# A change to a kernel

A Trainium2 kernel in Tile. Each change is traced through the code before it is run; then its result is given, and at the end why.

## The inputs

From the reference program:

~~~python
D_MODEL = 1024
BATCH = 1
SEQ = 512
DEPTH = 2
N_MEM = 256
N_MIXERS = 2
N_A = (DEPTH + 1) // 2
N_B = DEPTH // 2
MIX_WIDTH = D_MODEL
MEM_HEADS = 4
MEM_HEAD_DIM = MIX_WIDTH // 4 // MEM_HEADS
MEM_WIDTH = MEM_HEADS * MEM_HEAD_DIM
MIXER_WIDTH = MIX_WIDTH - MEM_WIDTH
GLA_HEADS = 4
GLA_DV = MIXER_WIDTH // GLA_HEADS
GLA_DK = GLA_DV // 2
GLA_HK = GLA_HEADS * GLA_DK
GLA_GATE_RANK = 16
GLA_GATE_TAU = 16.0
GLA_CHUNK = 64
GLA_IN = 2 * GLA_HK + MIXER_WIDTH + GLA_GATE_RANK + MEM_WIDTH + MIX_WIDTH
DIL_GROUPS = ((128, 1), (512, 4), (2048, 16))
DIL_HEADS = 6
DIL_HEAD_DIM = MIXER_WIDTH // DIL_HEADS
DIL_IN = len(DIL_GROUPS) * 3 * MIXER_WIDTH + MEM_WIDTH + MIX_WIDTH
ROPE_THETA = 500000.0
ROPE_DIM = DIL_HEAD_DIM // 4
NORM_EPS = 1e-6
CTX_LEN = 256
GRID_W = 64
HG_WIDTH = D_MODEL // 2
HG_DIM = 128
HG_HEADS = HG_WIDTH // HG_DIM
CHUNK = 64
DA_WIDTH = D_MODEL // 4
DA_HEADS = 4
DA_V = DA_WIDTH // DA_HEADS
DA_QK = DA_V // 2
Q_BLOCK = 128
FT_GROUPS = 4
def setup_inputs(seed=0):
    out = dict(first_inputs(seed))
    for name, value in second_inputs(seed + 1).items():
        if name != "x":
            out[name + "_2"] = value
    return out
def setup_inputs(seed=0):
    import zlib
    import numpy as np
    out = dict(_drawn_inputs(seed))
    spreads = {}
    factors = {'mem_norm_w': 8.0,
     'norm_w': 2.813,
     'b_gate': 2.694,
     'gla_norm_w': 5.505,
     'norm_g_2': 3.02,
     'hg_lb_logits_2': 8.0,
     'hg_onorm_2': 8.0,
     'da_subln_2': 8.0}
    for name, (base, spread) in spreads.items():
        noise = np.random.default_rng([zlib.crc32(name.encode()), seed]).standard_normal(out[name].shape)
        drawn = base * np.exp(spread * noise) if base else spread * noise
        out[name] = __import__('jax').numpy.asarray(drawn.astype(out[name].dtype))
    for name, factor in factors.items():
        out[name] = (out[name] * factor).astype(out[name].dtype)
    return out
~~~

## The kernel

This version passes the check below. Parts that the changes do not touch are left out, as marked.

~~~python
import math
from contextlib import ExitStack
import numpy as np
import concourse.bass as bass
import concourse.tile as tile
from concourse import mybir
F32 = mybir.dt.float32
F32R = mybir.dt.float32r
U8 = mybir.dt.uint8
BF16 = mybir.dt.bfloat16
AF = mybir.ActivationFunctionType
ALU = mybir.AluOpType
# ... lines 13 to 16 left out
T = 512
CT = 256
# ... lines 19 to 118 left out
def constants():
# ... lines 120 to 155 left out
    lo = np.zeros((128, 5, 32), np.float32)
# ... lines 157 to 181 left out
    for _ in g:
# ... lines 183 to 189 left out
class Filler:
# ... lines 191 to 203 left out
    def drain(self):
        while self.gens:
            drain(self.gens.pop(0))
class Builder:
    def __init__(self, tc, A, out, dbg=None):
        self.tc, self.nc, self.A, self.out = tc, tc.nc, A, out
# ... lines 210 to 216 left out
    def t(self, pool, shape, dt=F32, tag=None, bufs=None):
        self.n += 1
        if pool is getattr(self, "ps", None):
            bufs = self.psb[tag]
        kw = {} if bufs is None else {"bufs": bufs}
        return pool.tile(list(shape), dt, name=f"{tag}_{self.n}", tag=tag, **kw)
    def wsplit(self, src, shape, hp=3000, whl=None, mirror=None):
# ... lines 224 to 226 left out
        with self.tc.high_priority(offset=hp):
            raw = self.t(self.wraw, [128, 1024], F32, "raw")
# ... lines 229 to 237 left out
            lo = self.t(whl, [128, 1024], F32R, "lo")
# ... lines 239 to 258 left out
    def mm_a(self, *a):
        drain(self.mm_a_g(*a))
# ... lines 261 to 299 left out
    def norm_pre(self, pool, x, bufs=2):
# ... lines 301 to 304 left out
    def norm_post(self, pool, xn, a, b, dst, sl, phases=None):
        nc = self.nc
        dh, dl = dst
        for kk in range(2):
            ps = self.t(self.ps, [128, 4, 128], F32, "tp")
            hf = self.t(pool, [128, 4, 128], F32, "hf", bufs=2)
# ... lines 311 to 331 left out
    def norm_tile(self, pool, x, a, b, dst, c, bufs=2):
# ... lines 333 to 337 left out
    def h_tiles(self, pool, ctx=False):
# ... lines 339 to 343 left out
    def mod_steps(self, p, todo, bufs):
# ... lines 345 to 347 left out
        for l, r in todo:
            nv = 2 if l == 0 or r < 2 else 1
            gate = r in (2, 5)
            md = self.t(p, [128, 2, 8], F32, "grow", 1) if gate else self.mod[l][{0: 0, 1: 1, 3: 2, 4: 3}[r]]
            for k in range(8):
                with self.tc.high_priority(offset=1000):
                    raw = self.t(p, [128, 1024], F32, "bgraw", bufs)
# ... lines 355 to 383 left out
        for _ in range(n):
# ... lines 385 to 393 left out
    def pool(self, ctx, name, bufs=1, **kw):
        return ctx.enter_context(self.tc.tile_pool(name=name, bufs=bufs, reuse_waits="tile", **kw))
    def prologue(self, ctx):
        nc, A = self.nc, self.A
        c = self.const = self.pool(ctx, "const")
        self.wraw = self.pool(ctx, "wraw", 2)
# ... lines 400 to 411 left out
        nc, A, c = self.nc, self.A, self.const
# ... lines 413 to 429 left out
        with self.tc.high_priority(offset=2000):
# ... lines 431 to 461 left out
        with self.tc.high_priority(offset=2000):
# ... lines 463 to 474 left out
    def split_into(self, src, h, l):
        return (self.nc.scalar.activation(out=h, in_=src, func=AF.Copy),
                self.nc.vector.tensor_tensor(out=l, in0=src, in1=h.bitcast(F32), op=ALU.subtract))
# ... lines 478 to 492 left out
    def out_dense(self, l, toks, part, half0, pre, post):
        nc = self.nc
        with self.tc.tile_pool(name=self.uid("wo"), bufs=1, reuse_waits="tile") as wp:
# ... lines 496 to 506 left out
            for c, st in toks:
                wait.append((c, half(1, st)))
                if late:
                    post(*late.pop(0))
                if len(wait) > 1:
                    i, ps = wait.pop(0)
                    late.append((i, pre(i, ps)))
            i, ps = wait.pop()
# ... lines 515 to 520 left out
        nc, A = self.nc, self.A
# ... lines 522 to 534 left out
    def mem_stages(self, p, kv, qm, os, cols, done):
# ... lines 536 to 538 left out
        def front(it):
            _, t, h = it
# ... lines 541 to 556 left out
        def back(it):
            _, t, h = it
# ... lines 559 to 576 left out
    def gate(self, os, st, half, c, th=None, o=False):
        if th is not None:
            st[half, c] = th
        if o:
            st[half, c, "o"] = True
        if (half, c) in st and (half, c, "o") in st:
            d = os[c][:, 512 * half:512 * half + 512]
            self.nc.vector.tensor_tensor(out=d, in0=d, in1=st.pop((half, c)), op=ALU.mult)
# ... lines 585 to 593 left out
    def features(self, src, dst, c):
        nc = self.nc
        for kk in range(2):
# ... lines 597 to 600 left out
            hi, lo = [q[:, 4 * kk:4 * kk + 4, 128 * c:128 * c + 128] for q in dst]
            nc.scalar.activation(out=hi, in_=ps, func=AF.Copy, scale=0.5)
            nc.vector.scalar_tensor_tensor(lo, ps, 0.5, hi.bitcast(F32), ALU.mult, ALU.subtract)
    def w_out(self, w, brT, res, rows, pre, post, fill, cols):
        nc = self.nc
        xs = [self.load_x(res, rows(c), 0, "res") for c in range(4)]
        with self.tc.tile_pool(name=self.uid("wo"), bufs=4, reuse_waits="tile") as wp:
# ... lines 608 to 623 left out
    def gla_layer(self, hp, kvp, res, before):
        nc, tc, A = self.nc, self.tc, self.A
        ctx = ExitStack()
# ... lines 627 to 629 left out
        with tc.high_priority(offset=20000):
# ... lines 631 to 634 left out
        hT = self.h_tiles(hp)
# ... lines 636 to 651 left out
        with tc.high_priority(offset=10000), tc.manual_schedule(engines={mybir.EngineType.DVE, mybir.EngineType.Activation}):
# ... lines 653 to 662 left out
        ms = [self.load_x(np_, A["mem"], i, "x0", 4) for i in range(2)]
# ... lines 664 to 700 left out
        def decay():
            ts = []
            for c in range(3):
                ps = self.t(self.ps, [128, 512], F32, "at")
                nc.tensor.matmul(ps, lhsT=wgu[:, 128 * c:128 * c + 128], rhs=gl, start=True, stop=True)
                t1, t2, t3 = [self.t(e, [128, 512], F32, f"t{i}", bufs=3) for i in (1, 2, 3)]
# ... lines 707 to 755 left out
        for _ in decay():
# ... lines 757 to 762 left out
        for _ in pipe([("m", t, h) for t in range(2) for h in range(4)],
                      *self.mem_stages(l, self.kv[0], qm, os, lambda c: slice(128 * c, 128 * c + 128), lambda c: None)):
# ... lines 765 to 771 left out
        def scan():
            S = None
            for tt in range(4):
# ... lines 775 to 804 left out
                for h2 in range(2):
                    ps = self.t(self.ps, [128, 512], F32, "at")
                    for j in range(2):
# ... lines 808 to 810 left out
                        nc.tensor.matmul(d, lhsT=at[:, h], rhs=vt[:, tt, 192 * h:192 * h + 192], start=True, stop=not inter,
                                         skip_group_check=True)
                        for c in inter:
                            nc.tensor.matmul(d[64 * c:64 * c + 64], lhsT=qh[:, h, 128 * tt + 64 * c:128 * tt + 64 * c + 64],
# ... lines 815 to 824 left out
                for half in range(2):
                    self.gate(os, st, half, tt, o=True)
        fill = Filler(self.gates_g(l2, A["wa_g"], toks, os, st, 6))
        for _ in scan():
# ... lines 829 to 831 left out
        for tt in range(4):
            self.features(os[tt], brT, tt)
        ctx.close()
        before()
        return brT
    def dil_values(self, vp, hT, hh, vs):
        nc, A = self.nc, self.A
        v = vs[hh] = [self.t(vp[0], [128, 4, 384], F32, "v0", 1)]
        def v12(p, ps):
            nc.scalar.copy(v[1][:, p], ps[:, :384])
            nc.vector.tensor_copy(v[2][:, p, :128], ps[:, 384:])
        d = self.t(self.dr, [4, 4, 32, 384], F32, "v0d")
        def v0(r, ps):
            y = self.t(vp[0], [128, 384], F32, "v0y", 2)
            nc.scalar.copy(y, ps)
            for b in range(4):
                nc.sync.dma_start(d[b, r], y[32 * b:32 * b + 32])
        yield from self.dense_b_g([(A["wb_v0"][hh, i], (2, 384)) for i in range(4)], self.phase_tiles(hT), v0)
# ... lines 850 to 852 left out
        yield from self.dense_b_g([(A["wb_v1"][hh, i], (2, 512)) for i in range(4)], self.phase_tiles(hT), v12)
        yield from self.dense_b_g([(A["wb_v2"][hh, i], (4, 256)) for i in range(2)], self.phase_tiles(hT),
                                  lambda p, ps: nc.scalar.copy(v[2][:, p, 128:], ps))
    def first_units(self, hT, st):
        mm = self.nc.tensor.matmul
        def part(sl):
            n = 4 * (sl.stop - sl.start)
            xh, xl = [x.rearrange("p k (r m) -> p k r m", r=4)[:, :, :, sl] for x in hT]
            for u in range(2):
# ... lines 862 to 865 left out
                for i, (w, x) in enumerate(((wh, xh), (wh, xl), (wl, xh))):
# ... lines 867 to 872 left out
    def phase_tiles(self, xT):
        return self.tok_tiles([(xT, 0, T)])
    def dil_layer(self, hp, hT, vp, vs, first, fill, res, before):
        nc, tc, A = self.nc, self.tc, self.A
        ctx = ExitStack()
        l = self.pool(ctx, "dil")
# ... lines 879 to 882 left out
        os = [self.t(res, [128, 1024], F32, "res") for _ in range(4)]
# ... lines 884 to 886 left out
        seg = [(hT, 0, T)]
        qk = {}
        def rope_fn(dst, q):
            def fn(ps, o, n):
# ... lines 891 to 895 left out
                else:
                    nc.scalar.copy(dst, ps)
# ... lines 898 to 905 left out
        def head(h):
            qk[h] = []
            for g in range(3):
                q = self.t(l, [128, 512], F32, f"q{g}", 2)
                if h == g == 0:
                    k = kp[0]
                    for u, f in enumerate((rope_fn(q, True), rope_fn(k[:, :, 32:], False))):
                        f(first[u][0], 0, T)
                    qk[h].append((q, k))
# ... lines 915 to 922 left out
                qk[h].append((q, k))
# ... lines 924 to 946 left out
        def back(it):
            h, p = it
            pT, den = st.pop(it)
# ... lines 950 to 960 left out
            if h == 3:
                self.gate(os, gs, 0, p, o=True)
# ... lines 963 to 965 left out
        kinds = {"d": (front, mid, back),
                 "m": self.mem_stages(l, self.kv[1], qm, os, lambda p: slice(128 * p, 128 * p + 128),
                                      lambda p: self.gate(os, gs, 1, p, o=True))}
# ... lines 969 to 972 left out
        for hh in range(2):
# ... lines 974 to 977 left out
            for i in range(len(seq) + 2):
                if i < len(seq):
                    it = seq[i]
                    if it[1] == 0 and it[0] != "m":
                        h = it[0]
                        fill.drain()
                        if h < 5:
                            fill.gens.append(head(h + 1))
                            cols = DIL_COLS[1 if h == 2 else 0]
                        else:
                            fill.gens += [self.dense_s_g(A["wb_a"][36 + j], seg, qmfn(j)) for j in range(2)]
                            fill.gens.append(self.gates_g(l, A["wb_g"], self.phase_tiles(hT), os, gs, 4))
# ... lines 990 to 997 left out
            if hh == 0:
                drain(self.dil_values(vp, hT, 1, vs))
# ... lines 1000 to 1002 left out
        ctx.close()
# ... lines 1004 to 1010 left out
    def segs(self, hT, hc, ctx_on=True):
        s = [(hT, 0, T)]
        if hc is not None and ctx_on:
            s.append((hc, T, CT))
        return s
    def dense_s_g(self, src, segs, fn):
        w = self.wsplit(src, (KT, 128))
        for xT, o, n in segs:
            ps = self.t(self.ps, [128, 512], F32, "acc")
# ... lines 1020 to 1022 left out
    def dense_b_g(self, us, toks, fn):
        us = [self.wsplit(*u) for u in us]
        n = us[0][0].shape[-1]
        for c, st in toks:
            ps = self.t(self.ps, [128, 512], F32, "acc")
# ... lines 1028 to 1030 left out
    def tok_tiles(self, segs):
        r = []
        for xT, o, n in segs:
            for i in range(n // 128):
                sl = slice(128 * i, 128 * i + 128)
                r.append((o // 128 + i, lambda k, xT=xT, sl=sl: (xT[0][:, k, sl], xT[1][:, k, sl])))
        return r
    def hgrn_dense(self, p, l, h, segs_q, segs, W, st):
        nc, wi = self.nc, W
        N = T + CT
        F = self.t(p, [128, 2, N], F32, "F", 3)
        q = self.t(p, [128, N], F32, "q", 2)
        st[h] = F, q
        def gate(slot, d):
            def fn(ps, o, n):
                f = F[:, slot, o:o + n]
                nc.scalar.activation(out=f, in_=ps, func=AF.Tanh, scale=0.5)
                if l == 0:
                    nc.scalar.activation(out=f, in_=f, func=AF.Copy, scale=0.5, bias=0.5)
                else:
                    nc.scalar.activation(out=f, in_=f, func=AF.Identity, scale=self.fc[:, 0, d, h:h + 1],
                                         bias=self.fc[:, 1, d, h:h + 1])
            return fn
# ... lines 1054 to 1058 left out
        yield from self.dense_s_g(wi[3 * h + 1], segs, gate(1, 0))
        yield from self.dense_s_g(wi[3 * h + 2], segs, gate(0, 1))
    def hgrn_chain(self, p, sp, l, h, vt, oh, NQ, F, q):
        nc = self.nc
        N = T + CT
# ... lines 1064 to 1070 left out
        ksum = self.t(p, [128, N], F32, "w3", NW)
        nc.gpsimd.tensor_tensor(out=ksum[:, :NQ], in0=K2[:, 0, :NQ], in1=K2[:, 1, :NQ], op=ALU.add)
        def other_half(lev):
            B = 2 << lev
            KM = self.t(p, [128, N], F32, "w3", NW)
            nc.scalar.copy(KM[:, :NQ], ap3(K2, 0, [[B, NQ // B], [N + B // 2, 2], [1, B // 2]]))
# ... lines 1077 to 1087 left out
        nc.scalar.copy(SL[:, :nch].rearrange("p c j -> p (c j)"), ps[:, :32 * nch])
        yield
        for lev in range(7):
            B = 2 << lev
# ... lines 1092 to 1107 left out
            elif B == 64:
                nc.scalar.copy(ST[:, :nch].rearrange("p c j -> p (c j)"), ps[:, :NQ])
                for j in range(4):
                    sl = slice(32 * j, 32 * j + 32)
                    nc.scalar.copy(ST[sl, :nch, sl], SL[sl, :nch])
# ... lines 1113 to 1121 left out
            fa = ap3(F, 0, [[N, 2], [B, N // B]])
            nc.vector.tensor_tensor(out=fa, in0=fa, in1=ap3(F, hb, [[N, 2], [B, N // B]]), op=ALU.mult)
# ... lines 1124 to 1126 left out
        for d, order in enumerate(orders):
# ... lines 1128 to 1130 left out
            kt = self.t(p, [128, N], F32, "w3", NW).rearrange("p (c j) -> p c j", j=128)
            for lo_, hi_ in (((0, 3), (4, 6)) if d == 0 else ((1, 6),)):
                nc.scalar.copy(kt[:, lo_:hi_].rearrange("p c j -> p (c j)"), pt[:, 128 * lo_:128 * hi_])
            kts.append(kt)
        yield
        for d, order in enumerate(orders):
# ... lines 1137 to 1141 left out
            for i, c in enumerate(order[:-1]):
                Sn = self.t(sp, [128, 128], F32, "S", 10)
                if S is None:
                    nc.scalar.copy(Sn, ps[:, 128 * c:128 * c + 128])
# ... lines 1146 to 1152 left out
        for c in range(nch):
            o = po[:, 128 * c:128 * c + 128]
            mms = [(ST[:, c], vt[:, c, 128 * h:128 * h + 128])]
            if c in Sd[0]:
                mms.append((Q2[:, 1, 128 * c:128 * c + 128], Sd[0][c]))
            if c in Sd[1]:
                mms.append((Q2[:, 0, 128 * c:128 * c + 128], Sd[1][c]))
            for i, (a, b) in enumerate(mms):
                nc.tensor.matmul(o, lhsT=a, rhs=b, start=(i == 0), stop=(i == len(mms) - 1))
        sq = self.t(p, [128, N], F32, "w3", NW)
# ... lines 1163 to 1169 left out
    def diff_prep(self, p, W, segs, nq, j):
        nc = self.nc
        N = T + CT
        shuf = [16 * (i // 16) + (i % 16 + 8) % 16 for i in range(32)]
        self.qk = getattr(self, "qk", {})
        for nm, ui, sg in (("q", j, segs[:1] if nq == T else segs), ("k", 2 + j, segs)):
            yh = self.t(p, [128, N], F32R, "yh", 2)
            yl = self.t(p, [128, N], F32R, "yl", 2)
            def split(src, o, n, yh=yh, yl=yl, sc=-(32 ** -0.5) if nm == "q" else None):
                if sc is None:
                    self.split_into(src, yh[:, o:o + n], yl[:, o:o + n])
                else:
                    nc.scalar.activation(out=yh[:, o:o + n], in_=src, func=AF.Copy, scale=sc)
                    nc.vector.scalar_tensor_tensor(yl[:, o:o + n], src, sc, yh[:, o:o + n].bitcast(F32), ALU.mult, ALU.subtract)
            def fn(ps, o, n, split=split):
                with self.tc.high_priority(offset=PREP_HP):
# ... lines 1186 to 1196 left out
            parts = (yh, yh, yl, yl) if nm == "q" else (yh, yl, yh, yl)
            if j == 0:
                self.qk[j, nm] = parts
# ... lines 1200 to 1202 left out
            for m in range(4):
                for i, y in enumerate(parts):
                    nc.gpsimd.dma_start(d[m, i, :, :n], y[32 * m:32 * m + 32, :n].bitcast(F32))
    def diff_stack(self, p, h, nq):
        N = T + CT
        maps = [[], []]
        for nm, n in (("q", nq), ("k", N)):
            for m in range(2):
                t = self.t(p, [128, N], F32R, nm.upper() + "S", 4)
                src, o = self.qk[h // 2, nm], 2 * (h % 2) + m
                if h < 2:
                    eng = self.nc.scalar if h == 0 and nm == "k" else self.nc.gpsimd
                    for i, y in enumerate(src):
# ... lines 1216 to 1218 left out
                maps[m].append(t)
        return maps
    def diff_front(self, p, l, maps, c):
        nc = self.nc
        N = T + CT
        k0 = 0 if c < 4 else T
# ... lines 1225 to 1227 left out
        for m in range(2):
# ... lines 1229 to 1238 left out
            P.append(e)
# ... lines 1240 to 1244 left out
    def diff_back(self, p, h, c, front, dv, od):
        nc = self.nc
        W, rd, k0, nk = front
        wT = self.t(p, [128, T + CT], F32, "wT", 2)
        for o in range(0, nk, 512):
# ... lines 1250 to 1253 left out
            nc.scalar.copy(wT[:, o:o + n], pt[:, :n])
# ... lines 1255 to 1261 left out
        nc.scalar.copy(o2, po[:, :128])
        nc.tensor.matmul(po[:, 128:], lhsT=o2, rhs=self.ident2, start=True, stop=True)
        nc.scalar.activation(out=od[:, c, 64 * h:64 * h + 64], in_=po[:, 128:], func=AF.Copy, scale=rd[:, 0:1])
    def mixer(self, l, hp, hT, hc, vx, vt, fill):
        nc, tc, A = self.nc, self.tc, self.A
        both = self.segs(hT, hc)
        qseg = both if l == 0 else both[:1]
        W = A["wi_a"][l]
        nt = 6 if l == 0 else 4
        NQ = 128 * nt
        ctx = ExitStack()
        mx = self.pool(ctx, f"mx{l}")
        oh = self.t(mx, [128, nt, 512], F32, "oh")
        dv = self.t(mx, [128, 6, 256], F32, "dv")
        ha, hb = ExitStack(), ExitStack()
        if vt is None:
            vt, fill = self.scan_values(l, self.pool(vx, f"vx{l}", side="right"), both)
        hg = [self.pool(hb, f"hge{l}"), self.pool(ha, f"hgo{l}", side="right")]
        def dvfn(c, ps):
            nc.scalar.copy(dv[:, c], ps)
# ... lines 1282 to 1290 left out
        while chains:
            for i, g in list(chains.items()):
                if next(g, "end") == "end":
                    chains.pop(i)
                    if i == 2:
                        hb.close()
                        dp = self.pool(ctx, f"dp{l}")
# ... lines 1298 to 1300 left out
                        fill.gens.append(prep[0])
            fill.step(HG_COLS[l] if h < 4 or len(chains) > 1 else HG_LAST[l])
            if not fill.gens and h < 4 and len(chains) < 2:
                chains[h] = self.hgrn_chain(hg[h % 2], hg[1], l, h, vt, oh, NQ, *st[h])
                h += 1
                fill.gens.append(dense[h] if h < 4 else self.dense_b_g([(A["wi_dv"][l, i], (4, 256)) for i in range(2)], toks, dvfn))
        fill.drain()
        ha.close()
        da = self.pool(ctx, f"da{l}")
        def gfn(c, ps):
            th = self.t(da, [128, 512], F32, "gth", 2)
# ... lines 1312 to 1314 left out
        od = self.t(da, [128, nt, 256], F32, "od")
# ... lines 1316 to 1319 left out
        def fourier():
            cs = self.t(da, [128, 128], F32, "cs64")
# ... lines 1322 to 1324 left out
            if l == 0:
                groups.append([slice(T, T + 128), slice(T + 128, T + 256)])
            for j in range(2):
                uT = self.t(da, [128, 768], F32, "uT")
                yield from self.dense_s_g(W[16 + j], qseg, lambda ps, o, n: nc.scalar.copy(uT[:, o:o + n], ps))
                u = [self.t(dp, [128, 768], F32R, n, 2) for n in ("yh", "yl")]
                for gi, g in enumerate(groups):
                    n = 128 * len(g)
                    ps = self.t(self.ps, [128, 512], F32, "tp")
                    for i, sl in enumerate(g):
                        nc.tensor.matmul(ps[:, 128 * i:128 * i + 128], lhsT=uT[:, sl], rhs=cs, start=True, stop=True)
                    self.split_into(ps[:, :n], *[q[:, T * gi:T * gi + n] for q in u])
                    yield 4 * n
                U.append(u)
# ... lines 1339 to 1342 left out
            segs = [("l", "dft_l", 0, T)]
            if l == 0:
                segs.append(("c", "dft_c", T, CT))
            for nm, w, c0, n in segs:
                wh, wl = self.wsplit(A[w], (n // 128, CT))
                for j in range(2):
                    ps = self.t(self.ps, [128, 512], F32, "acc")
                    for i in range(n // 128):
                        uh, ul = [q[:, c0 + 128 * i:c0 + 128 * i + 128] for q in U[j]]
                        d = ps[:, 256 * (i // 2):256 * (i // 2) + 256]
                        for q, (a, b) in enumerate(((uh, wh), (ul, wh), (uh, wl))):
                            nc.tensor.matmul(d, lhsT=a, rhs=b[:, i], start=(i % 2 == 0 and q == 0), stop=(i % 2 == 1 and q == 2))
                        yield 3 * CT
# ... lines 1356 to 1358 left out
                    nc.scalar.copy(h[:, :256], ps[:, :256])
                    if n == T:
                        nc.vector.tensor_tensor(out=h[:, 256:512], in0=h[:, :256], in1=ps[:, 256:], op=ALU.subtract)
# ... lines 1362 to 1365 left out
                    self.split_into(y, br[nm][0][:, 6 + j], br[nm][1][:, 6 + j])
                    yield FT_COLS[0]
            yield from sc
        def to_features(c, src, k0, scale):
# ... lines 1370 to 1374 left out
            hi, lo = [q[:, k0:k0 + n, 128 * cc:128 * cc + 128] for q in b]
            nc.scalar.activation(out=hi, in_=ps, func=AF.Copy, scale=scale)
            nc.vector.scalar_tensor_tensor(lo, ps, scale, hi.bitcast(F32), ALU.mult, ALU.subtract)
# ... lines 1378 to 1384 left out
        def attn_out(c):
            sq = self.t(da, [128, 768], F32, "P", NP)[:, :256]
# ... lines 1387 to 1396 left out
        for h in range(4):
            if h == 0:
                stacks = [self.diff_stack(da, i, NQ) for i in range(2)]
                fill.step(DA_FIRST)
            elif h < 3:
                while fill.gens and fill.gens[0] is prep[1]:
                    fill.step(512)
                stacks.append(self.diff_stack(da, h + 1, NQ))
            maps = stacks[h]
            for c in order:
                fr = self.diff_front(da, l, maps, c)
                fill.step(DA_COLS[l])
                if pend:
                    self.diff_back(da, *pend[-1], dv, od)
                if h == 3 and len(pend) > 3 * nt + 1:
                    while "l" not in br or (l == 0 and "c" not in br):
                        fill.step(512)
                    attn_out(pend[-2][1])
                pend.append((h, c, fr))
        fill.step(DA_LAST)
        self.diff_back(da, *pend[-1], dv, od)
# ... lines 1418 to 1423 left out
        ctx.close()
        return brT, brc, vt
    def gate_row(self, p, l, s, v, bufs=1):
# ... lines 1427 to 1429 left out
    def res_half(self, p, ps, G, n, ss, early):
        self.sumsq(ps, ss[:, n:n + 1])
        d = ps if early else self.t(p, [128, 512], F32, "dy", 2)
        (self.nc.gpsimd if early else self.nc.vector).tensor_tensor(out=d, in0=ps, in1=G[:, 512 * n:512 * n + 512], op=ALU.mult)
        return d
    def res_end(self, y, x, d, ss, i, dst):
        nc = self.nc
        r = self.rstd2(ss)
        for n in range(2):
            sl = slice(512 * n, 512 * n + 512)
            nc.vector.scalar_tensor_tensor(y[:, sl], d[n], r, x[:, sl], ALU.mult, ALU.add)
            if dst is not None:
# ... lines 1442 to 1445 left out
    def hidden(self, l, ms, segs, fp, NN, bufs, fa, late=None, post=None):
        nc, A = self.nc, self.A
        ph, pl, w = {}, {}, {}
        for m in ms:
            ph[m] = self.t(fp, [128, NN], F32R, "ph", bufs)
            pl[m] = self.t(fp, [128, NN], F32R, "pl", bufs)
            w[m] = [self.wsplit(A["wf_in"][l, 2 * m + i], (KT, 128)) for i in range(2)]
        todo = 2 * len(ms) * (len(segs) - 1)
        for xT, o, off, n in segs:
            for m in ms:
                for i in range(2):
                    if late and todo <= len(late):
                        post(*late.pop(0))
                    todo -= 1
                    ps = self.t(self.ps, [128, 512], F32, "acc")
                    self.mm_a(ps[:, :n], w[m][i], xT, off, n)
                    if i == 0:
                        a = self.t(fp, [128, 512], F32, "fa", fa)[:, :n]
                        nc.scalar.activation(out=a, in_=ps[:, :n], func=AF.Tanh, scale=0.5)
                        nc.vector.scalar_tensor_tensor(a, a, 1.0, ps[:, :n], ALU.add, ALU.mult)
                nc.vector.scalar_tensor_tensor(a, a, 0.5, ps[:, :n], ALU.mult, ALU.mult)
                self.split_into(a, ph[m][:, o:o + n], pl[m][:, o:o + n])
        return ph, pl
    def token_sums(self, hT, tt, xy):
        nc = self.nc
        h, l = [[[x[:, 4 * k:4 * k + 4, 256 * t:256 * t + 256].bitcast(F32) for t in range(2)] for k in range(2)] for x in hT]
        x, y = xy
        def op(o, a, b, op, e=nc.vector):
            e.tensor_tensor(out=o, in0=a, in1=b, op=op)
        op(y, l[0][1], l[0][0], ALU.subtract, nc.gpsimd)
        op(x, h[0][1], h[0][0], ALU.subtract)
        op(x, x, y, ALU.add)
        self.split_into(x, *tt[0])
        op(y, h[1][1], x, ALU.subtract)
        op(y, y, l[1][1], ALU.add)
        self.split_into(y, *tt[1])
        op(x, h[1][1], h[0][1], ALU.subtract, nc.gpsimd)
        op(y, h[1][0], y, ALU.subtract)
        op(y, y, l[1][0], ALU.add)
        self.split_into(y, *tt[3])
# ... lines 1486 to 1516 stand in the diff
                mm(ps, lhsT=wh[:, 4 * o + k], rhs=xh[:, k], start=(first and k == 0), stop=False, skip_group_check=True)
                mm(ps, lhsT=wh[:, 4 * o + k], rhs=xl[:, k], start=False, stop=False, skip_group_check=True)
            for k in range(4):
                mm(ps, lhsT=wl[:, 4 * o + k], rhs=xh[:, k], start=False, stop=(k == 3), skip_group_check=True)
# ... lines 1521 to 1568 stand in the diff
        order = [4, 5, 0, 1, 2, 3] if l == 0 else [0, 1, 2, 3]
        with tc.tile_pool(name=f"psm{l}", bufs=2, space=PSUM, reuse_waits="tile") as pp:
            self.ps, self.psb = pp, {"acc": 2, "tp": 2, "at": 2}
            brT, brc, part = self.mixer(l, hp, hT, hc, vx, vt, fill)
        hy = ExitStack()
        hp0, hp = hp, self.pool(hy, f"hy{l}")
        with tc.tile_pool(name=f"psf{l}", bufs=2, space=PSUM, reuse_waits="tile") as pp, ExitStack() as c1:
            self.ps, self.psb = pp, {"acc": 6, "tp": 2}
            segs = self.segs(brT, brc)
            toks = sorted(self.tok_tiles(segs), key=lambda t: order.index(t[0]))
            nv = len(segs)
            hT = self.h_tiles(hp)
            hc = self.h_tiles(hp, True) if l == 0 else None
            rp = self.pool(c1, f"rs{l}")
            fa = 1 if l == 0 else 3
            def sums():
                if l == 0:
                    t = [self.t(fp, [128, 4, 256], F32R, "T1", 2) for _ in range(2)]
                    for g in ("G", "xt", "xn"):
                        t += [self.t(rp, [128, 4, 256], F32R, g, 2) for _ in range(2)]
                    return list(zip(t[::2], t[1::2]))
                t = [x.rearrange("p k (j n) -> p (k j) n", n=256) for x in self.h_tiles(hp0)]
                return [[x[:, 4 * i:4 * i + 4] for x in t] for i in range(4)]
            def raws(m):
                if l == 0:
                    pool, tag = ((fp, "raw"), (self.wraw, "raw"))[m % 2]
                    return [self.t(pool, [128, 1024], F32, tag, 2) for _ in range(2)]
                t = self.t(hp0, [128, 2, 1024], F32, ("hThc", "hTlc")[m % 2])
                return t[:, 0], t[:, 1]
# ... lines 1598 to 1600 left out
            def half0(c, d):
                v = c // 4
                if v not in G:
                    G[v] = self.gate_row(rp, l, 0, v, 2)
                ss = self.t(self.small, [128, 2], F32, "ss2", 7)
                first[c] = ss, self.res_half(rp, d, G[v], 0, ss, True)
            def pre(c, ps):
                v = c // 4
                y = self.load_x(rp, (src, srcc)[v], c - 4 * v, "xt", xb)
                ss, d = first.pop(c)
                self.res_end(y, y, [d, self.res_half(rp, ps, G[v], 1, ss, False)], ss, c - 4 * v, (self.xd, self.xcd)[v])
                if stop == "mix" and v == 0:
                    nc.sync.dma_start(self.out[128 * c:128 * c + 128, :], y)
                return self.norm_pre(rp, y)
            def post(c, xn):
                v = c // 4
                self.norm_post(rp, xn, *self.norm_vecs(l, 1, v), (hT, hc)[v], slice(128 * c - T * v, 128 * c - T * v + 128))
            self.hf_act = True
            late = self.out_dense(l, toks, part, half0, pre, post)
            vx.close()
            if l == 0:
                hx.close()
            if stop == "mix":
                hy.close()
                return
            yp = self.pool(c1, f"y{l}", nt)
            fx = ExitStack()
            fp = self.pool(fx, f"ff{l}")
            if l == 0:
                self.bg = self.mod_steps(self.pool(fx, "bgf"), [(0, 5)] + [(1, r) for r in range(6)], 1)
                self.pace = BG_COLS[1]
            halves = [(hT, 256 * i, 256 * i, 256) for i in range(2)]
# ... lines 1633 to 1638 stand in the diff
                last = ci == len(chunks) - 1
                if last:
                    G = [self.gate_row(rp, l, 1, v, 2) for v in range(nv)]
                if last and l == 0:
                    fx.close()
                    fp = self.pool(fx, "ffl")
                ph, pl = {}, {}
# ... lines 1646 to 1662 stand in the diff
                    if us[n] is None:
                        us[n] = [self.wsplit(A["wf_out"][l, n, m // 2], (2, 512), whl=wl) for m in ch[::2]]
                    sl = slice(128 * c, 128 * c + 128)
                    ps = self.t(self.ps, [128, 512], F32, "acc")
                    self.mm_b(ps, lambda k: (ph[ch[k]][:, sl], pl[ch[k]][:, sl]), us[n], len(ch))
                    hs = slice(512 * n, 512 * n + 512)
                    if ci == 0:
                        if n == 0:
                            ys[c] = self.t(yp, [128, 1024], F32, "y")
                        nc.scalar.copy(ys[c][:, hs], ps)
                    else:
                        nc.vector.tensor_tensor(out=ys[c][:, hs], in0=ys[c][:, hs], in1=ps, op=ALU.add)
                if not last:
# ... lines 1676 to 1681 stand in the diff
                pend = []
                for i, c in enumerate(order):
                    v = c // 4
                    ss, d = self.t(self.small, [128, 2], F32, "ss2", 7), []
                    for n in range(2):
                        part(c, n)
                        d.append(self.res_half(rp, ys[c][:, 512 * n:512 * n + 512], G[v], n, ss, n == 0))
                    dst = (self.out if l == 1 else self.xd, None)[v]
                    x = self.load_x(rp, (self.xd, self.xcd)[v], c - 4 * v, "xt", xb)
                    self.res_end(ys[c], x, d, ss, c - 4 * v, dst)
                    if l == 1:
                        continue
                    if stop == "l0" and v == 0:
                        nc.sync.dma_start(self.out[128 * c:128 * c + 128, :], ys[c])
                    xn = self.norm_pre((rp, nl)[i // 2 % 2], ys[c])
                    if i == 0:
                        hT, hc = self.h_tiles(hp), self.h_tiles(hp, True)
                        vt, fill = self.scan_values(1, self.pool(vx, "vx1", side="right"), self.segs(hT, hc))
                    def post1(c, xn):
                        v = c // 4
                        self.norm_post(rp, xn, *self.norm_vecs(1, 0, v), (hT, hc)[v], slice(128 * c - T * v, 128 * c - T * v + 128))
                    pend.append((c, xn))
                    while len(pend) > (FF_SKEW if i < nt - 1 else 0):
                        post1(*pend.pop(0))
# ... lines 1706 to 1711 left out
        return hy, hp, hT, hc, vt, fill
    def block1(self, hx, vx, stop=None):
        nc, tc, A = self.nc, self.tc, self.A
        with ExitStack() as c1:
            res = self.pool(c1, "res", 4)
            cb, ha, hb, vc, nx = [ExitStack() for _ in range(5)]
# ... lines 1718 to 1720 left out
            self.psb = {"acc": 4, "tp": 2, "at": 2}
            q = {}
            def before():
                q["hb"] = self.pool(hb, "hb")
                q["hT"] = self.h_tiles(q["hb"])
# ... lines 1726 to 1732 left out
            def post(c, xn):
                self.norm_post(q["np"], xn, self.vec("norm_w", 8, 8), None, q["hT"], None, c)
# ... lines 1735 to 1737 left out
            fill = Filler(*self.first_units(q["hT"], first))
            self.w_out(A["wo"][0], brT, res, lambda c: A["x"][128 * c:128 * c + 128], pre, post, fill, 3 * KT * WO_FILL[0])
            fill.drain()
            fill = Filler(self.dil_values(q["vp"], q["hT"], 0, vs))
# ... lines 1742 to 1747 left out
            q["vp"].append(self.pool(vc, "dv1"))
            def before():
# ... lines 1750 to 1756 left out
                q["hc"] = self.h_tiles(q["hx"], True)
                q["h"] = self.h_tiles(q["hx"])
                q["vx"] = self.pool(vx, "vx", side="right")
                for i in range(2):
                    x = self.load_x(np_, A["ctx"], i, "xn", 2)
                    r = self.rms_tile(x)
                    nc.vector.tensor_scalar(x, x, r, None, ALU.mult)
                    self.norm_post(np_, x, *self.norm_vecs(0, 0, 1), q["hc"], slice(128 * i, 128 * i + 128))
# ... lines 1765 to 1777 left out
            brT = self.dil_layer(q["hb"], q["hT"], q["vp"], vs, first, fill, res, before)
            vt, fill = self.scan_values(0, q["vx"], self.segs(q["h"], q["hc"]))
# ... lines 1780 to 1782 left out
        return q["hx"], q["h"], q["hc"], vt, fill
    def run(self, stop=None):
        with ExitStack() as ctx:
            self.prologue(ctx)
            hx, vx = ExitStack(), ExitStack()
            r = self.block1(hx, vx, stop)
            if stop not in ("gla", "dil", "b1"):
                r = self.layer2(0, hx, vx, *r, self.xd, self.A["ctx"], stop)
# ... lines 1791 to 1797 left out
def kernel(**inputs):
# ... lines 1799 to 1802 left out
    data.update(constants())
# ... lines 1804 to 1807 left out
    out = nc.dram_tensor("out_dram", (T, D), F32, kind="ExternalOutput").ap()
# ... lines 1809 to 1811 left out
    return r.results[0]["out_dram"].reshape(1, T, D)
~~~

## The check

Each version is built for the chip and then run in the instruction-level simulator with its race detector on. The run must end, and the outputs must be finite and agree with the reference within bounds. A version can fail by a data race, a semaphore race, a deadlock, NaN or inf, wrong values, a read of memory that it has not written, or a refusal by the build. The simulator fills memory that was never written with NaN and refuses most reads of bytes that still belong to an earlier tile. Tile gives a tile its slot at its first write; tiles of one tag take their slots in the order in which the code first writes them, while other ready work may be reordered; a deadlock over slots is found when the kernel is built.

## Change 1, to the kernel above

~~~diff
--- before.py
+++ after.py
@@ -1486,31 +1486,30 @@
         op(x, x, l[1][1], ALU.add)
         op(x, x, l[0][1], ALU.subtract)
         self.split_into(x, *tt[2])
-    def hidden_7(self, l, m, hT, tt, hc, fp, rp, NN, raws, fa):
+    def sevens(self, l, hT, tt, hc, fp, rp, NN, raws, fa):
         nc, A = self.nc, self.A
         mm = nc.tensor.matmul
-        ph = self.t(fp, [128, NN], F32R, "ph", 4)
-        pl = self.t(fp, [128, NN], F32R, "pl", 4)
         b11, b21, b22 = [[x[:, 4 * k:4 * k + 4, o:o + 256] for x in hT] for k, o in ((0, 0), (1, 0), (1, 256))]
         t1, t2, t3, t4 = tt
+        raw, ws, tails = {}, {}, []
         def parts(r, n=1024):
             h = self.t(self.whl, [128, 1024], F32R, "hi")
             o = self.t(self.whl, [128, 1024], F32R, "lo")
             nc.scalar.activation(out=h[:, 1024 - n:], in_=r[:, 1024 - n:], func=AF.Copy)
             nc.vector.tensor_tensor(out=o[:, 1024 - n:], in0=r[:, 1024 - n:], in1=h[:, 1024 - n:].bitcast(F32), op=ALU.subtract)
             return [x.rearrange("p (a b) -> p a b", a=KT) for x in (h, o)]
-        with self.tc.high_priority(offset=3000):
-            ra, rb = raws()
-            nc.sync.dma_start(ra, A["wf_in"][l, 2 * m].rearrange("p a b -> p (a b)"))
-            nc.sync.dma_start(rb, A["wf_in"][l, 2 * m + 1].rearrange("p a b -> p (a b)"))
-            w0 = parts(ra)
-            w3 = parts(rb, 512 if hc is None else 1024)
+        def load(m):
+            with self.tc.high_priority(offset=3000):
+                raw[m] = raws(m)
+                for i, r in enumerate(raw[m]):
+                    nc.sync.dma_start(r, A["wf_in"][l, 2 * m + i].rearrange("p a b -> p (a b)"))
+        def sums(m):
+            ra, rb = raw[m]
+            ws[m] = [parts(ra), parts(rb, 512 if hc is None else 1024)]
             a11, a12, a21, a22 = ra[:, :512], ra[:, 512:], rb[:, :512], rb[:, 512:]
             for o, x, y, op in ((a22, a21, a22, ALU.add), (a21, a11, a21, ALU.subtract), (a11, a22, a11, ALU.subtract),
                                 (a12, a12, a11, ALU.subtract)):
                 nc.gpsimd.tensor_tensor(out=o, in0=x, in1=y, op=op)
-            w2 = parts(rb)
-            w1 = parts(ra)
         def prod(ps, w, o, x, first):
             (wh, wl), (xh, xl) = w, x
             for k in range(4):
@@ -1521,48 +1520,63 @@
             self.tick(12 * 256)
         def acc():
             return self.t(self.ps, [128, 512], F32, "acc")[:, :256]
-        da, db = [self.t(rp, [128, 512], F32, "dy", 2) for _ in range(2)]
-        c2 = self.t(rp, [128, 512], F32, "hf", 2)
-        s1, s4, s5, c12, c21, c22 = da[:, :256], da[:, 256:], db[:, :256], db[:, 256:], c2[:, :256], c2[:, 256:]
-        r1, r7 = acc(), acc()
-        ctx = []
-        prod(r1, w0, 0, b11, True)
-        nc.scalar.copy(s1, r1)
-        if hc is not None:
-            ctx.append(acc())
-            self.mm_a(ctx[0], w0, hc, 0, CT)
-        prod(r7, w3, 1, t4, True)
-        nc.scalar.copy(s4, r7)
-        if hc is not None:
-            ctx.append(acc())
-            self.mm_a(ctx[1], w3, hc, 0, CT)
-        prod(r1, w0, 1, b21, False)
-        r5 = acc()
-        prod(r5, w2, 1, t1, True)
-        nc.scalar.copy(s5, r5)
-        nc.gpsimd.tensor_tensor(out=s5, in0=s5, in1=s4, op=ALU.subtract)
-        prod(r7, w2, 0, t3, False)
-        r2 = acc()
-        prod(r2, w1, 0, t2, True)
-        nc.vector.tensor_tensor(out=s1, in0=s1, in1=r2, op=ALU.add)
-        nc.vector.tensor_tensor(out=c21, in0=s1, in1=r7, op=ALU.add)
-        nc.vector.tensor_tensor(out=c22, in0=c21, in1=s5, op=ALU.add)
-        prod(r5, w1, 1, b22, False)
-        nc.vector.tensor_tensor(out=c12, in0=s1, in1=r5, op=ALU.add)
         def gate(a, x):
             nc.scalar.activation(out=a, in_=x, func=AF.Tanh, scale=0.5)
             nc.vector.scalar_tensor_tensor(a, a, 1.0, x, ALU.add, ALU.mult)
-        if ctx:
-            a = self.t(fp, [128, 512], F32, "fa", fa)[:, :CT]
-            gate(a, ctx[0])
-            nc.vector.scalar_tensor_tensor(a, a, 0.5, ctx[1], ALU.mult, ALU.mult)
-            self.split_into(a, ph[:, T:], pl[:, T:])
-        a = self.t(fp, [128, 512], F32, "fa", fa)
-        gate(a[:, :256], r1)
-        gate(a[:, 256:], c12)
-        nc.vector.scalar_tensor_tensor(a, a, 0.5, c2, ALU.mult, ALU.mult)
-        self.split_into(a, ph[:, :T], pl[:, :T])
-        return {m: ph}, {m: pl}
+        def tail():
+            while tails:
+                tails.pop(0)()
+        def hidden(m, then):
+            ph = self.t(fp, [128, NN], F32R, "ph", 4)
+            pl = self.t(fp, [128, NN], F32R, "pl", 4)
+            w0, w3 = ws.pop(m)
+            ra, rb = raw.pop(m)
+            w2 = parts(rb)
+            r1, r7 = acc(), acc()
+            prod(r1, w0, 0, b11, True)
+            da, db = [self.t(rp, [128, 512], F32, "dy", 2) for _ in range(2)]
+            c2 = self.t(rp, [128, 512], F32, "hf", 2)
+            s1, s4, s5, c12, c21, c22 = da[:, :256], da[:, 256:], db[:, :256], db[:, 256:], c2[:, :256], c2[:, 256:]
+            nc.scalar.copy(s1, r1)
+            tail()
+            ctx = []
+            if hc is not None:
+                ctx.append(acc())
+                self.mm_a(ctx[0], w0, hc, 0, CT)
+            prod(r7, w3, 1, t4, True)
+            nc.scalar.copy(s4, r7)
+            w1 = parts(ra)
+            if hc is not None:
+                ctx.append(acc())
+                self.mm_a(ctx[1], w3, hc, 0, CT)
+            prod(r1, w0, 1, b21, False)
+            then()
+            r5 = acc()
+            prod(r5, w2, 1, t1, True)
+            nc.scalar.copy(s5, r5)
+            nc.gpsimd.tensor_tensor(out=s5, in0=s5, in1=s4, op=ALU.subtract)
+            prod(r7, w2, 0, t3, False)
+            if ctx:
+                a = self.t(fp, [128, 512], F32, "fa", fa)[:, :CT]
+                gate(a, ctx[0])
+                nc.vector.scalar_tensor_tensor(a, a, 0.5, ctx[1], ALU.mult, ALU.mult)
+                self.split_into(a, ph[:, T:], pl[:, T:])
+            r2 = acc()
+            prod(r2, w1, 0, t2, True)
+            a = self.t(fp, [128, 512], F32, "fa", fa)
+            gate(a[:, :256], r1)
+            nc.vector.tensor_tensor(out=s1, in0=s1, in1=r2, op=ALU.add)
+            nc.vector.tensor_tensor(out=c21, in0=s1, in1=r7, op=ALU.add)
+            nc.vector.tensor_tensor(out=c22, in0=c21, in1=s5, op=ALU.add)
+            prod(r5, w1, 1, b22, False)
+            def end():
+                nc.vector.tensor_tensor(out=c12, in0=s1, in1=r5, op=ALU.add)
+                gate(a[:, 256:], c12)
+                nc.vector.scalar_tensor_tensor(a, a, 0.5, c2, ALU.mult, ALU.mult)
+                self.split_into(a, ph[:, :T], pl[:, :T])
+            tails.append(end)
+            return ph, pl
+        return load, sums, hidden, tail
     def layer2(self, l, hx, vx, hp, hT, hc, vt, fill, src, srcc, stop=None):
         nc, tc, A = self.nc, self.tc, self.A
         nt = 6 if l == 0 else 4
@@ -1633,6 +1647,7 @@
             ctxs = [(hc, T, 0, CT)] if l == 0 else []
             ends = [0, 2, 6, 10, 14, 18, 20, 22] if l == 0 else [0, 2, 6, 10, 14, 18, 22]
             chunks = [list(range(a, b)) for a, b in zip(ends, ends[1:])]
+            end7 = ends[-2] if l == 0 else ends[-1]
             ys = {}
             vt = fill = None
             for ci, ch in enumerate(chunks):
@@ -1646,17 +1661,26 @@
                 if ci:
                     self.hf_act = last
                 seven = ci > 0 and not (last and l == 0)
-                for ms in [ch] if ci == 0 else [[m] for m in ch]:
-                    if seven:
-                        h, lo = self.hidden_7(l, ms[0], hT, tt, hc, fp, rp, 128 * nt, lambda: raws(ms[0]), fa)
-                    else:
+                if seven:
+                    for m in ch:
+                        def then():
+                            if m + 1 in ch:
+                                s7[1](m + 1)
+                                if m + 2 < end7:
+                                    s7[0](m + 2)
+                        ph[m], pl[m] = s7[2](m, then)
+                    s7[3]()
+                else:
+                    for ms in [ch] if ci == 0 else [[m] for m in ch]:
                         h, lo = self.hidden(l, ms, ctxs + halves if ci == 0 else [(hT, 0, 0, T)] + ctxs, fp, 128 * nt,
                                             2 if last and l == 0 else 4, 3 if last and l == 0 else fa, late if ci == 0 else None, post)
-                    ph.update(h)
-                    pl.update(lo)
+                        ph.update(h)
+                        pl.update(lo)
                 if ci == 0:
                     tt = sums()
                     self.token_sums(hT, tt, [x.rearrange("p (k n) -> p k n", n=256) for x in raws(0)])
+                    s7 = self.sevens(l, hT, tt, hc, fp, rp, 128 * nt, raws, fa)
+                    s7[0](ch[-1] + 1)
                 us = [None, None]
                 wl, nl = [self.pool(fx, n, 2) for n in ("wl", "nl")] if last and l == 0 else (None, None)
                 def part(c, n):
@@ -1676,6 +1700,10 @@
                     for n in range(2):
                         for c in order:
                             part(c, n)
+                        if n == 0 and ch[-1] + 1 < end7:
+                            s7[1](ch[-1] + 1)
+                    if ch[-1] + 2 < end7:
+                        s7[0](ch[-1] + 2)
                     if ci == len(chunks) - 2:
                         self.pump(100)
                     continue
~~~

### Trace

1. The hunks in diff order.
- `hidden_7` becomes `sevens`, which returns `load`, `sums`, `hidden`, `tail`. The dicts `raw`, `ws` and the list `tails` are new. `load` writes the raw tiles (l=0: `fp`/`self.wraw` tag "raw"; l=1: `hp0` tags "hThc"/"hTlc"). `sums` makes two hi/lo pairs and the in-place GpSimd sums.
- The product part is reordered: tiles "ph","pl" (4), "dy" (2), "hf" (2), "fa" (1 or 3), PSUM "acc" (6 banks). The last gate, multiply and split go into `end`, run by `tail()`.
- `end7` is 20 for l=0 and 22 for l=1.
- The chunk loop calls `hidden(m, then)`, and `then` calls `sums(m+1)` and `load(m+2)`.
- After `token_sums`: `s7` is made and `load(2)` called.
- After the n=0 parts: `sums(ch[-1]+1)`. After all parts: `load(ch[-1]+2)`.

2. Does every m get load, then sums, then hidden, once?
- Chunk 0 is [0,1]: load(2), then sums(2) after n=0, then load(3).
- Chunk [2..5]: hidden(2) runs sums(3), load(4). hidden(3) runs sums(4), load(5). hidden(4) runs sums(5), load(6). hidden(5) runs nothing, since 6 is not in `ch`. The parts then run sums(6), load(7).
- l=0, chunk [14..17]: hidden(16) gives sums(17), load(18); the parts give sums(18), load(19). Chunk [18,19]: hidden(18) gives sums(19), and 20 < 20 fails. hidden(19) gives nothing; 20 and 21 fail both guards after the parts. No raw tile is left over at `fx.close()`.
- l=1, last chunk [18..21]: sums(19), load(20); sums(20), load(21); sums(21). 22 < 22 fails.
- `then` reads loop variable `m`, but it is called inside its own trip. All keys exist before `pop`.

3. Are the weight values the same? `sums` makes `parts(ra), parts(rb, 512 ...)` before the four GpSimd ops, and `w2 = parts(rb)`, `w1 = parts(ra)` follow in `hidden`. These are the old contents. For l=1 `w3` has only columns 512 to 1023 written, and `prod(r7, w3, 1, t4, True)` reads index 4*1+k, which is 512 upward. The read of w3 with `o=0` form, `mm_a(ctx[1], w3, ...)`, is only under `hc is not None`. No unwritten bytes are read.

4. Raw slots. For l=0 odd m takes both slots of `self.wraw` "raw", which `wsplit` also uses. Can a `wsplit` wait on a raw tile whose readers come behind it?
- load(3) comes after chunk 0's last `wsplit`. raw[3] is last read by `w1 = parts(ra)` in hidden(3), before load(5). raw[5] is last read in hidden(5), before the `us[0]` wsplit. load(7) comes after the `us[1]` wsplit. No wf_out split falls inside a holding span.
- Even m: token_sums' raws(0) is read before load(2). raw[2] is last read in hidden(2) by `parts(ra)`, and load(4) is in `then`, later.
- l=1 has one slot per parity: raw[2], read out before load(4); raw[3], before load(5). The x, y views of raws(0) are read by `token_sums` before load(2). Closed.

5. The hi/lo slots in `self.whl`. Its bufs stand in left-out lines. Chunk 0 with `ms = [0, 1]` holds w[0][0], w[0][1], w[1][0], w[1][1] across all segments, so at least four such pairs appear to fit. In hidden(m): w0, w3, w2, w1 make four. `then()` makes w0', w3' of m+1 after `prod(r1, w0, 1, b21, False)` and after both w3 reads, so two pairs are releasable. w2' is written in the next `hidden`, after `prod(r7, w2, 0, t3, False)`; w1' comes after `prod(r5, w1, 1, b22, False)`. Chunk boundary: `us[0]` two, sums(6) two, then `us[1]` two after every n=0 read of `us[0]`. hidden(6)'s w2 and w1 follow the n=1 reads. At most four at every point, in code order.

6. PSUM "acc", six slots. In hidden for l=0: r1, r7, ctx0, ctx1, r5, r2 make six. The previous r5 is kept for `end`. At the new `prod(r1, ...)` the previous r1 has been read by `gate(a[:, :256], r1)`, r7 by the c21 add, r2 by the s1 add, ctx[0] by its gate and ctx[1] by the multiply after it. So one is held and one is new; the tail then comes before ctx0 and r7 are first written. By r2 the six are all of one m. The `part` calls of the chunk start after `s7[3]()`. Closed.
Accumulation: r1, r7 and r5 each start with `first=True` in their own bank and continue with `first=False`. The Trainium skill's PSUM page says engine reads do not change `has_written`, so continuing after the copy adds. Each tile is one bank, and Tile orders the copy against the second product.

7. "dy" has two slots: da and db. In hidden(3), `nc.scalar.copy(s1, r1)` is the first write of the new da, while both slots are held by hidden(2)'s da and db. Those are still read by `end` of m=2, and `tail()` comes one line after the copy. Is this a deadlock?
The copy cannot take a slot until `tensor_tensor(out=c12, in0=s1, in1=r5)` of m=2 has run. That instruction's inputs are s1 and r5 of m=2; its output is c12 in the old db, which already has its slot. None comes from the new copy. Its producers are `prod(r5, w1, 1, b22, False)` and the s1 add of m=2, both earlier. It is DVE work, ready while the copy waits, and ready work may pass the blocked first write. After it, old da has no accessors and the new s1 gets a slot.
The other tail ops: Tanh on c12 into `a` (already placed), the multiply with c2 (held), the split into ph/pl of m=2. None reads a result of the new hidden. New db is first written at `copy(s5, r5)`, after the tail. So the wait graph has no cycle, though it leans on reordering across one traced line.

8. Does that reordering meet another tag order? For l=1 the first write of ph(2) is in the tail, before ph(3)'s in the next tail. The ph(6) first write follows all parts of chunk [2..5]. "ph" has four slots for four m. "hf": old c2 held plus new c2 makes two, and the new c2 is first written at c21, after the tail. "fa" with one slot for l=0: the ctx `a` is first written after the tail released the old one; the main `a` follows the ctx split in code. All close on code order.

9. Values of the reordered arithmetic. s1 = r1a + r2, c21 = s1 + r7, c22 = c21 + s5, c12 = s1 + r5. The s1 add comes after its copy and before c21. `gate(a[:, :256], r1)` comes after r1's second product. r7 is complete with `prod(r7, w2, 0, t3, False)` before c21. s5 -= s4 comes before c22. `end` pairs c12 with c22 and r1 with c21 through `c2`, as before. `end` captures the main `a`, which is bound after the ctx one.

10. Are ph/pl complete when `part` reads them? The [:, :T] columns of the chunk's last m come from `end`; `s7[3]()` is called before `part`. The ctx columns T onward are written in `hidden`. Without that call they would be unwritten; it is there. At ci=0 and in the last l=0 chunk the old `hidden` path with `ph.update(h)` remains.

11. Operands and lifetimes: each moved op keeps its engine and memories; the GpSimd ops touch only SBUF (s5, s4 and the raw halves). `t1..t4` and b11.. are bound after `sums()` and `token_sums`, and `hT` is rebound only in the last l=0 chunk, which does not use `s7`. No pool gains a tag or size. The bodies of `tick` and `mod_steps` are partly left out; the printed part uses its own "bgraw" tag.

12. Weighing: nothing found gives wrong values or unwritten reads. The riskiest new access is the first write of s1 before `tail()` with both "dy" slots held. It closes because `tensor_tensor(out=c12, in0=s1, in1=r5)` depends on nothing from the new m. The remaining risk is a build deadlock there or over the unseen `whl` count. The forecast is a pass.

Verdict before the run: it passes the check (chance of passing: 77 in 100).

### Result

The version passed the check.

## Why change 1 passed

A near version deadlocked:

~~~text
DeadlockException: Deadlock detected!
Tile raw_2241_12135 (needed by I-12136, InstDMACopy from kernel.py::232) is waiting for a slot of tag 'raw' of pool 'wraw' (bufs=2); all of that tag's slots are held by raw_2239_12131, raw_2240_12132.
Tile bgraw_2271_12265 (needed by I-12266, InstDMACopy from kernel.py::355) is waiting for a slot of tag 'bgraw' of pool 'bgf' (bufs=1); all of that tag's slots are held by bgraw_2255_12193.
Tile xt_2911_17052 (needed by I-17053, InstDMACopy from kernel.py::336) is waiting for a slot of tag 'xt' of pool 'rs0' (bufs=2); all of that tag's slots are held by xt_2231_12103, xt_2232_12104.
[cut]
~~~

From that version to this one:

~~~diff
--- before.py
+++ after.py
@@ -1648,4 +1648,5 @@
             ends = [0, 2, 6, 10, 14, 18, 20, 22] if l == 0 else [0, 2, 6, 10, 14, 18, 22]
             chunks = [list(range(a, b)) for a, b in zip(ends, ends[1:])]
+            end7 = ends[-2] if l == 0 else ends[-1]
             ys = {}
             vt = fill = None
@@ -1663,10 +1664,9 @@
                 if seven:
                     for m in ch:
-                        nxt = m + 1 if m + 1 < (ends[-2] if l == 0 else ends[-1]) else None
                         def then():
-                            if nxt in ch:
-                                s7[1](nxt)
-                            if nxt is not None and nxt + 1 < (ends[-2] if l == 0 else ends[-1]):
-                                s7[0](nxt + 1)
+                            if m + 1 in ch:
+                                s7[1](m + 1)
+                                if m + 2 < end7:
+                                    s7[0](m + 2)
                         ph[m], pl[m] = s7[2](m, then)
                     s7[3]()
@@ -1682,5 +1682,4 @@
                     s7 = self.sevens(l, hT, tt, hc, fp, rp, 128 * nt, raws, fa)
                     s7[0](ch[-1] + 1)
-                    s7[0](ch[-1] + 2)
                 us = [None, None]
                 wl, nl = [self.pool(fx, n, 2) for n in ("wl", "nl")] if last and l == 0 else (None, None)
@@ -1702,6 +1701,8 @@
                         for c in order:
                             part(c, n)
-                        if n == 0 and (l == 1 or ci < len(chunks) - 2):
+                        if n == 0 and ch[-1] + 1 < end7:
                             s7[1](ch[-1] + 1)
+                    if ch[-1] + 2 < end7:
+                        s7[0](ch[-1] + 2)
                     if ci == len(chunks) - 2:
                         self.pump(100)
~~~

The real risk is load order on tag "raw" of pool `wraw`, which has two slots. For odd m in layer 0, `raws(m)` takes both, and `wsplit` uses the same tag.

The near version ran `s7[0](ch[-1] + 2)`, that is load(3), before chunk 0's `wf_out` splits. Its message has `raw_2241` (line 232, inside `wsplit`) waiting on `raw_2239` and `raw_2240`. The number in a tile's name is the counter in `t`, so these two are the tiles made just before that split, which are raw[3]. These are released only after sums(3) and, in hidden(3), `w2 = parts(rb)` for the one and `w1 = parts(ra)` for the other. Those `parts` tiles share the hi/lo tags of `self.whl` and are first written, in code order, behind the blocked split's own, so the cycle closes. The `bgraw` and `xt` waits are likely consequences.

Its `then` also called load(7) in hidden(5), ahead of that chunk's splits: the same trap again (not run separately).

Here `if m + 2 < end7` sits under `if m + 1 in ch`, and the chunk-end `s7[0](ch[-1] + 2)` follows every `part`. So no split lies between an odd load and its last reader. The rule is the message's slot wait plus the stated first-write order within a tag.

On a chip. No chip run of this version is shown, and a pass in the simulator leaves that open.

The trace in hindsight. The forecast was right. Step 4 decided it: "No wf_out split falls inside a holding span", the exact property that the near version lacked. The last step nevertheless ranked the "dy" first write above the raw slots as the riskiest place. Step 5 rested on a left-out slot count for `self.whl`, inferred from `ms = [0, 1]`; step 7 rested on ready DVE work passing the blocked `nc.scalar.copy(s1, r1)`. The pass settles that neither deadlocks in the build.

To carry over. When a prefetch is moved earlier into a pool tag that a weight-split helper also uses, list every split between the prefetch and its last reader. If the prefetch takes all of the tag's slots and those readers' tiles queue behind the split's own on another tag, the build deadlocks.
